# A change to a kernel

A Trainium2 kernel in Tile. Each change is traced through the code before it is run; then its result is given, and at the end why.

## The reference

~~~python
import jax, jax.numpy as jnp
from jax import lax
import numpy as np
D_MODEL = 1024
BATCH = 1
SEQ = 2048
DEPTH = 1
HEAD_DIM = 64
MIX_WIDTH = D_MODEL
FOX_HEADS = (MIX_WIDTH // 2) // HEAD_DIM
SWA_Q_HEADS = (MIX_WIDTH // 2) // HEAD_DIM
SWA_KV_HEADS = 2
SWA_GROUP = SWA_Q_HEADS // SWA_KV_HEADS
WINDOW = 128
Q_BLOCK = 128
ROPE_THETA = 10000.0
RMS_EPS = 1e-6
FOX_W = FOX_HEADS * HEAD_DIM
SWA_W = SWA_Q_HEADS * HEAD_DIM
SWA_KV_W = SWA_KV_HEADS * HEAD_DIM
IN_SIZES = (FOX_W, FOX_W, FOX_W, FOX_HEADS, FOX_W, SWA_W, SWA_KV_W, SWA_KV_W, SWA_W)
IN_WIDTH = FOX_W * 4 + FOX_HEADS + SWA_W * 2 + SWA_KV_W * 2
kernel_name = "hybrid_fox_swa_sink_parallel_heads"
def rms_norm(x, g):
    xf = x.astype(jnp.float32)
    y = xf * lax.rsqrt(jnp.mean(xf * xf, axis=-1, keepdims=True) + RMS_EPS)
    return (y * g.astype(jnp.float32)).astype(x.dtype)
def rope(x, positions):
    half = HEAD_DIM // 2
    inv_freq = ROPE_THETA ** (-jnp.arange(half, dtype=jnp.float32) / half)
    ang = positions.astype(jnp.float32)[..., None] * inv_freq
    cos = jnp.cos(ang)[:, :, None, :]
    sin = jnp.sin(ang)[:, :, None, :]
    xf = x.astype(jnp.float32)
    x1, x2 = xf[..., :half], xf[..., half:]
    return jnp.concatenate([x1 * cos - x2 * sin, x2 * cos + x1 * sin], axis=-1).astype(x.dtype)
def forgetting_attention(q, k, v, f_logit):
    B, S, H, d = q.shape
    nb = S // Q_BLOCK
    cum = jnp.cumsum(jax.nn.log_sigmoid(f_logit.astype(jnp.float32)), axis=1)
    cum = cum.transpose(0, 2, 1)
    kh = k.transpose(0, 2, 1, 3)
    vh = v.transpose(0, 2, 1, 3)
    q_blocks = q.transpose(0, 2, 1, 3).reshape(B, H, nb, Q_BLOCK, d).transpose(2, 0, 1, 3, 4)
    c_blocks = cum.reshape(B, H, nb, Q_BLOCK).transpose(2, 0, 1, 3)
    key_pos = jnp.arange(S)
    scale = d ** -0.5
    def one_block(args):
        qb, cb, n = args
        s = jnp.einsum('bhqd,bhkd->bhqk', qb, kh, preferred_element_type=jnp.float32) * scale
        s = s + cb[..., None] - cum[:, :, None, :]
        q_pos = n * Q_BLOCK + jnp.arange(Q_BLOCK)
        causal = key_pos[None, :] <= q_pos[:, None]
        s = jnp.where(causal, s, -jnp.inf)
        p = jax.nn.softmax(s, axis=-1)
        return jnp.einsum('bhqk,bhkd->bhqd', p.astype(vh.dtype), vh)
    out = lax.map(one_block, (q_blocks, c_blocks, jnp.arange(nb)))
    return out.transpose(1, 0, 3, 2, 4).reshape(B, S, H * d)
def sliding_window_sink_attention(q, k, v, sinks):
    B, S, _, d = q.shape
    nb = S // Q_BLOCK
    qb = q.reshape(B, nb, Q_BLOCK, SWA_KV_HEADS, SWA_GROUP, d)
    def with_prev(t):
        t = t.reshape(B, nb, Q_BLOCK, SWA_KV_HEADS, d)
        prev = jnp.pad(t[:, :-1], ((0, 0), (1, 0), (0, 0), (0, 0), (0, 0)))
        return jnp.concatenate([prev, t], axis=2)
    kk, vv = with_prev(k), with_prev(v)
    s = jnp.einsum('bnqhgd,bnshd->bnhgqs', qb, kk, preferred_element_type=jnp.float32) * (d ** -0.5)
    i = jnp.arange(Q_BLOCK)[:, None]
    j = jnp.arange(2 * Q_BLOCK)[None, :]
    rel = i + Q_BLOCK - j
    band = (rel >= 0) & (rel < WINDOW)
    valid_blk = (jnp.arange(nb)[:, None, None] > 0) | (j[None] >= Q_BLOCK)
    mask = band[None] & valid_blk
    s = jnp.where(mask[None, :, None, None], s, -jnp.inf)
    sink = jnp.broadcast_to(
        sinks.astype(jnp.float32).reshape(SWA_KV_HEADS, SWA_GROUP)[None, None, :, :, None, None],
        s.shape[:-1] + (1,))
    p = jax.nn.softmax(jnp.concatenate([s, sink], axis=-1), axis=-1)[..., :-1]
    out = jnp.einsum('bnhgqs,bnshd->bnqhgd', p.astype(vv.dtype), vv)
    return out.reshape(B, S, SWA_Q_HEADS * d)
def setup_inputs(seed: int = 0) -> dict:
    key = jax.random.key(seed)
    ks = jax.random.split(key, 12)
    x = jax.random.normal(ks[0], (BATCH, SEQ, D_MODEL), jnp.float32)
    c = jax.random.normal(ks[1], (BATCH, D_MODEL), jnp.float32)
    positions = jnp.broadcast_to(jnp.arange(SEQ, dtype=jnp.int32)[None, :], (BATCH, SEQ))
    w_ada = jax.random.normal(ks[2], (DEPTH, D_MODEL, 3 * D_MODEL), jnp.float32) * (0.5 * D_MODEL ** -0.5)
    b_ada = jax.random.normal(ks[3], (DEPTH, 3 * D_MODEL), jnp.float32) * 0.02
    g_pre = 1.0 + 0.1 * jax.random.normal(ks[4], (DEPTH, D_MODEL), jnp.float32)
    w_in = jax.random.normal(ks[5], (DEPTH, D_MODEL, IN_WIDTH), jnp.float32) * D_MODEL ** -0.5
    b_fgate = jax.random.uniform(ks[6], (DEPTH, FOX_HEADS), jnp.float32, 1.0, 4.0)
    sinks = jax.random.normal(ks[7], (DEPTH, SWA_Q_HEADS), jnp.float32)
    w_out = jax.random.normal(ks[8], (DEPTH, MIX_WIDTH, D_MODEL), jnp.float32) * MIX_WIDTH ** -0.5
    g_post = 1.0 + 0.1 * jax.random.normal(ks[9], (DEPTH, D_MODEL), jnp.float32)
    return {"x": x, "c": c, "positions": positions, "w_ada": w_ada, "b_ada": b_ada,
            "g_pre": g_pre, "w_in": w_in, "b_fgate": b_fgate, "sinks": sinks,
            "w_out": w_out, "g_post": g_post}
def reference(x, c, positions, w_ada, b_ada, g_pre, w_in, b_fgate, sinks, w_out, g_post):
    B, S, _ = x.shape
    split_points = [int(v) for v in np.cumsum(IN_SIZES)[:-1]]
    for l in range(DEPTH):
        mod = jax.nn.silu(c) @ w_ada[l] + b_ada[l]
        shift, scale, gate = jnp.split(mod, 3, axis=-1)
        h = rms_norm(x, g_pre[l]) * (1.0 + scale[:, None, :]) + shift[:, None, :]
        proj = h @ w_in[l]
        qa, ka, va, fa, za, qb, kb, vb, zb = jnp.split(proj, split_points, axis=-1)
        oa = forgetting_attention(
            qa.reshape(B, S, FOX_HEADS, HEAD_DIM),
            ka.reshape(B, S, FOX_HEADS, HEAD_DIM),
            va.reshape(B, S, FOX_HEADS, HEAD_DIM),
            fa + b_fgate[l])
        oa = oa * jax.nn.silu(za)
        qb = rope(qb.reshape(B, S, SWA_Q_HEADS, HEAD_DIM), positions)
        kb = rope(kb.reshape(B, S, SWA_KV_HEADS, HEAD_DIM), positions)
        ob = sliding_window_sink_attention(qb, kb, vb.reshape(B, S, SWA_KV_HEADS, HEAD_DIM), sinks[l])
        ob = ob * jax.nn.silu(zb)
        y = jnp.concatenate([oa, ob], axis=-1) @ w_out[l]
        x = x + gate[:, None, :] * rms_norm(y, g_post[l])
    return x
_drawn_inputs = setup_inputs
def setup_inputs(seed=0):
    import zlib
    import numpy as np
    out = dict(_drawn_inputs(seed))
    spreads = {}
    factors = {'sinks': 8.0}
    for name, (base, spread) in spreads.items():
        noise = np.random.default_rng([zlib.crc32(name.encode()), seed]).standard_normal(out[name].shape)
        drawn = base * np.exp(spread * noise) if base else spread * noise
        out[name] = __import__('jax').numpy.asarray(drawn.astype(out[name].dtype))
    for name, factor in factors.items():
        out[name] = (out[name] * factor).astype(out[name].dtype)
    return out
~~~

## The kernel

This version passes the check below. Parts that the changes do not touch are left out, as marked.

~~~python
import math
from contextlib import ExitStack
import concourse.bass as bass
import concourse.tile as tile
from concourse import mybir
from concourse.bass_isa import ReduceOp
from concourse.masks import make_identity
from concourse._compat import with_exitstack
F32 = mybir.dt.float32
F16 = mybir.dt.float16
BF16 = mybir.dt.bfloat16
I16 = mybir.dt.int16
# ... lines 13 to 16 left out
P = 128
S = 2048
D = 1024
KT = D // P
NB = S // P
CH = 512
# ... lines 23 to 54 left out
):
    nc = tc.nc
    V, A, G, PE, SP = nc.vector, nc.scalar, nc.gpsimd, nc.tensor, nc.sync
# ... lines 58 to 66 left out
    const = ctx.enter_context(tc.tile_pool(name="const", bufs=1))
# ... lines 68 to 119 left out
    def early_pool(name, bufs):
        return early.enter_context(tc.tile_pool(name=name, bufs=bufs, side="right", reuse_waits="tile"))
# ... lines 122 to 134 left out
    dmaskT = const.tile([P, P], BF16, name="dmaskT")
# ... lines 136 to 179 left out
    def w_load(key, pieces, eng=None):
# ... lines 181 to 183 left out
        for col0, n in pieces:
            (eng or G).dma_start(raw[:, :, o:o + n], w_in0[:, col0:col0 + n].rearrange("(k p) n -> p k n", p=P))
            o += n
        wq[key] = [raw]
    def w_max(key):
# ... lines 189 to 192 left out
        G.dma_start(md[:], mx[:])
        wq[key].append(md)
    def w_back(key):
        mxr = mxp.tile([P, P], F32, tag="mxr", name="mxr")
        G.dma_start(mxr[:], wq[key].pop().rearrange("p o -> (p o)").partition_broadcast(P))
# ... lines 198 to 238 left out
    def o_store(on, pool, ci, rows_, cols_, eng, lag):
# ... lines 240 to 242 left out
        u0, u1 = rows_.start // P, rows_.stop // P
        oh = pool.tile([P, u1 - u0, 2, on.shape[-1]], F16, tag="oh", name="oh")
        def low():
            V.tensor_tensor(oh[:, :, 1], on, oh[:, :, 0], op=ALU.subtract)
            eng.dma_start(o_d[ci][u0:u1, :, :, cols_].rearrange("u n p c -> p (u n) c"),
                          oh[:].rearrange("p u n c -> p (u n) c"))
        after(lag, lambda: A.activation(oh[:, :, 0], on, AF.Copy))
        after(lag + 1, low)
# ... lines 251 to 300 left out
    def value_units(p, ci, vt):
        st_ = {}
        def unit(n_):
# ... lines 304 to 311 left out
            if n_ % 8 == 7:
# ... lines 313 to 316 left out
                def low():
                    for t in range(2):
                        V.scalar_tensor_tensor(lo[:, t], pv4[:, t], PS_SCALE, hi[:, t],
                                               op0=ALU.mult, op1=ALU.subtract)
                    release(st_[m])
                after(2, low)
        return [lambda n=n: unit(n) for n in range(16)]
    def evac_z(kt, key, ci):
        def evac(ps, free):
            t = op_.tile([P, CH], F32, tag="tz", name="tz")
            def mul():
                V.scalar_tensor_tensor(t[:], t[:], 1.0, ps, op0=ALU.add, op1=ALU.mult)
                free()
                G.dma_start(z_d[kt, :, ci * CH:(ci + 1) * CH], t[:])
# ... lines 331 to 340 left out
    def squares(ci, us=range(4)):
        if ci not in rstd:
# ... lines 343 to 346 left out
    def root(ci):
        ss, rst = rstd[ci]
        rsqrt_mean(rst, ss[:], 4, G if ci else None)
    def normal(ci, us=range(4)):
# ... lines 351 to 356 left out
    def turn(ci, k, px=None):
# ... lines 358 to 381 left out
    st = start.enter_context(tc.tile_pool(name="start", bufs=1, reuse_waits="tile"))
    wad = start.enter_context(tc.tile_pool(name="wad", bufs=8, reuse_waits="tile"))
    with tc.manual_schedule():
        rows = st.tile([P, P], F32, name="rows")
        posi = st.tile([P, CH], I32, name="posi")
        ifr = st.tile([P, 1], F32, name="ifr")
# ... lines 388 to 405 left out
        G.dma_start(snk[:], sinks[0].partition_broadcast(P))
        G.dma_start(bfg[:], b_fgate[0].partition_broadcast(P))
# ... lines 408 to 410 left out
        cols = st.tile([P, 40], F32, name="cols")
        V.tensor_copy(cols[:], bk[0][:, :40])
        th = st.tile([P, KT], F32, name="th")
        A.activation(th[:], cols[:, 0:8], AF.Tanh, scale=0.5)
        hc = st.tile([P, KT], F32, name="hc")
        V.tensor_scalar(hc[:], cols[:, 0:8], 0.5, None, op0=ALU.mult)
        V.scalar_tensor_tensor(sil[:], th[:], 1.0, hc[:], op0=ALU.add, op1=ALU.mult)
        silb = st.tile([P, KT, P], F32, name="silb")
        V.tensor_copy(silb[:], sil[:].unsqueeze(2).broadcast_to([P, KT, P]))
        pm = {1: [ps_x.tile([P, CH], F32, tag="x", name="pm") for _ in range(2)], 0: [bk[1], bk[2]]}
        acc = [st.tile([P, D], F32, name=f"acc{n}") for n in range(2)]
# ... lines 422 to 434 left out
        def ada_col(half, dst):
            for n in range(2):
                dg = acc[half][:, n * CH:(n + 1) * CH].rearrange("p (k n) -> p k n", k=4)
                V.tensor_tensor(dg, pm[half][n][:].rearrange("p (k n) -> p k n", k=4),
                                ident[:].unsqueeze(1).broadcast_to([P, 4, P]), op=ALU.mult)
                V.tensor_reduce(dst[:, 4 * n:4 * n + 4], dg, axis=AX.X, op=ALU.add)
        zero = st.tile([P, P], F32, name="zero")
        V.memset(zero[:], 0.0)
        dm32 = st.tile([P, P], F32, name="dm32")
        G.affine_select(dm32[:], zero[:], [[-1, P]], ALU.is_ge, NEG, base=0, channel_multiplier=1)
        dm32t = st.tile([P, P], F32, name="dm32t")
        G.affine_select(dm32t[:], zero[:], [[1, P]], ALU.is_ge, NEG, base=0, channel_multiplier=-1)
        G.affine_select(triu[:], ones[:], [[1, P]], ALU.is_ge, 0.0, base=0, channel_multiplier=-1)
        ang = st.tile([P, CH], F32, name="ang")
        kh = st.tile([P, CH], F32, name="kh")
        kl = st.tile([P, CH], F32, name="kl")
# ... lines 451 to 479 left out
        A.activation(dmaskT[:], dm32t[:], AF.Copy)
        def col8(name):
            return st.tile([P, KT], F32, name=name)
# ... lines 483 to 496 left out
        mx3 = st.tile([P, 2], F32, name="mx3")
# ... lines 498 to 503 left out
        m3 = st.tile([2, 1], F32, name="m3")
        V.tensor_reduce(m3[:], bk[0][0:2, 0:P], axis=AX.X, op=ALU.max)
        dg3 = st.tile([2, 2], F32, name="dg3")
# ... lines 507 to 544 left out
        bmx = st.tile([P, 1], F32, name="bmx")
# ... lines 546 to 548 left out
        bm = st.tile([1, 1], F32, name="bm")
# ... lines 550 to 552 left out
        ipH = st.tile([P, 1], F32, name="ipH")
# ... lines 554 to 598 left out
        if (p, ci) not in va_made:
# ... lines 600 to 602 left out
    def swa_pool(name, bufs, **kw):
        return swa.enter_context(tc.tile_pool(name=name, bufs=bufs, reuse_waits="tile", **kw))
# ... lines 605 to 615 left out
    def evac_rope(ci, finish, pool):
        cols_ = slice(ci * CH, (ci + 1) * CH)
        def evac(ps, free):
# ... lines 619 to 621 left out
            stg = (pool or abp).tile([P, 2, CH], F16, tag="st", name="stb")
# ... lines 623 to 629 left out
            def low():
                V.tensor_tensor(stg[:, 1, :], qc[:], stg[:, 0, :], op=ALU.subtract)
                finish(stg)
# ... lines 633 to 639 left out
            after(9, low)
# ... lines 641 to 648 left out
    def vb_units(ci):
        st_ = {}
        def unit(n_):
# ... lines 652 to 660 left out
            if n_ % 4 == 3:
# ... lines 662 to 666 left out
                def low():
                    for h in range(2):
                        V.scalar_tensor_tensor(vb[:, t0:t0 + 2, h, 64:128], ps2[:, :, 64 * h:64 * h + 64], PS_SCALE,
                                               vb[:, t0:t0 + 2, h, 0:64], op0=ALU.mult, op1=ALU.subtract)
                    V.scalar_tensor_tensor(fl[:, t0:t0 + 2, :], ps2[:, :, P:VB], kf[:],
                                           bfg[:].unsqueeze(1).broadcast_to([P, 2, 8]), op0=ALU.mult, op1=ALU.add)
                    release(n)
                after(1, high)
                after(2, low)
        return [lambda n=n: unit(n) for n in range(8)]
    def gates():
# ... lines 678 to 686 left out
        def sums():
# ... lines 688 to 709 left out
            V.tensor_tensor(inn, inn, tot[:].unsqueeze(2).broadcast_to([P, 4, 4, 8]), op=ALU.add)
# ... lines 711 to 720 left out
    class Pair:
        def __init__(self, j, i):
            self.j, self.i, self.g = j, i, j // 2
            self.blocks = [(i + e, max(i + e - 1, 0), 1 + min(i + e, 1)) for e in range(2)]
        def scores(self):
            self.pss = ps_s.tile([P, 2, CH], F32, tag="s", name="pss")
            q = ab[self.j, self.i // 4]
            for e, (i, k0, nk) in enumerate(self.blocks):
# ... lines 729 to 734 left out
        def maxima(self):
# ... lines 736 to 739 left out
            V.copy_predicated(s4[:, :, :, P:2 * P], dmask[:].bitcast(I16).unsqueeze(1).unsqueeze(1).broadcast_to([P, 2, 2, P]),
                              s4[:, :, :, 0:P])
            V.tensor_copy(s4[:, :, :, P - 1:P], snd[key][:].unsqueeze(1).unsqueeze(3).broadcast_to([P, 2, 2, 1]))
# ... lines 743 to 754 left out
        def turn(self):
# ... lines 756 to 759 left out
            self.ptt = [ptp.tile([P, 2, 4, P], F16, tag=f"pt{b}", name="ptb") if even else
                        stp.tile([P, 2, CH], F16, tag="st", name="ptb") for b in range(2)]
# ... lines 762 to 764 left out
            def split():
# ... lines 766 to 769 left out
                for n in range(2):
                    G.affine_select(ptt[0][:, n], fold[:, n], [[0, 4], [-1, P]], ALU.is_ge, 0.0,
                                    base=-1, channel_multiplier=1)
                    G.affine_select(ptt[1][:, n], fold[:, n], [[0, 4], [1, P]], ALU.is_ge, 0.0,
                                    base=0, channel_multiplier=-1)
            after(1, split)
        def pv(self):
            j, i = self.j, self.i
            po = ps_pv.tile([P, 4, 64], F32, tag="pv", name="pob")
            for e, (i_, k0, nk) in enumerate(self.blocks):
# ... lines 780 to 785 left out
            def out_():
                on = onp.tile([P, 2, P], F32, tag="on", name="on")
                V.tensor_tensor(on[:].rearrange("p e (h d) -> p (e h) d", h=2), po[:],
                                self.rinv[:].unsqueeze(2).broadcast_to([P, 4, 64]), op=ALU.mult)
                o_store(on[:], onp, i // 4, slice((i % 4) * P, (i % 4 + 2) * P), slice((4 + j) * P, (5 + j) * P), G, 1)
# ... lines 791 to 842 left out
    for ci in range(NCH):
# ... lines 844 to 870 left out
    N_PRO = len(punits)
# ... lines 872 to 885 left out
    def evac_qk(hd, ci):
        cols_ = slice(ci * CH, (ci + 1) * CH)
        def evac(ps, free):
            T = Ts[hd % 2]
            stg = stp.tile([P, 2, CH], F16, tag="st", name="stq")
            def lo():
                V.scalar_tensor_tensor(stg[:, 1, :], ps, PS_SCALE, stg[:, 0, :], op0=ALU.mult, op1=ALU.subtract)
                free()
                SP.dma_start(T[0:64, 0:2, cols_], stg[0:64, 0, :].unsqueeze(1).broadcast_to([64, 2, CH]))
# ... lines 895 to 903 left out
        j, ci = hd // 2, 2 * (hd % 2) + n
        return proj_units(f"za{j}", ci, evac_z(j, f"za{j}", ci))
    for ci in range(NCH):
# ... lines 907 to 943 left out
    with swa_order:
# ... lines 945 to 954 left out
        base = N_PRO
# ... lines 956 to 961 left out
        for n, wd in enumerate(windows):
            goal = base + (N_SWA - base) * (n + 1) // NW
# ... lines 964 to 1007 left out
    def fox_pool(name, bufs, **kw):
        return fox.enter_context(tc.tile_pool(name=name, bufs=bufs, reuse_waits="tile", **kw))
# ... lines 1010 to 1026 left out
    def gate_load(k):
        gw[k] = gat.tile([P, D], F32, tag="gw", name=f"gw{k}")
        src = {KT: b_ada[0, 2 * D:3 * D].partition_broadcast(P), KT + 1: g_post[0].partition_broadcast(P)}
        G.dma_start(gw[k][:], src[k] if k in src else w_ada0[k * P:(k + 1) * P, 2 * D:3 * D])
# ... lines 1031 to 1044 left out
    def const_rows(n, eng):
        for slot, r0, r1 in ((0, 64, 66), (2, 66, 68), (0, 68, 69)):
            eng.dma_start(Ts[n][r0:r1, slot, :].rearrange("p (u q) -> p u q", q=P),
                          fx["crow"][r0:r1, :].unsqueeze(1).broadcast_to([r1 - r0, NB, P]))
    def ext_rows(cols, w, places):
        px = bk[bank()][:]
        PE.matmul(px[0:LW, 0:P], cols, identh[:], start=True, stop=True)
        rw = fxr.tile([48, P], F16, tag="rw", name="rw")
        def put():
            A.activation(rw[0:w, :], px[0:w, 0:P], AF.Copy)
            for c0, n, dst in places:
                SP.dma_start(dst, rw[c0:c0 + n, :])
        after(1, put)
    vt, lk, lq = fx["vt"], fx["lk"], fx["lq"]
    Ts = [fxq.tile([P, 4, S], F16, name=f"T{n}") for n in range(2)]
    def key_limbs(hd):
        cv = sm(NB, "a_cv")
        V.tensor_scalar(cv[:], csum[:, hd, :], isc[f"qk{hd}"][:], None, op0=ALU.mult)
        for col, x_, nx in ((0, XA, True), (1, XB, True), (2, XC, False)):
            lc = lk[:, NB * col:NB * col + NB]
            V.tensor_scalar(lc, cv[:], 1.0 / x_, None, op0=ALU.mult)
            if nx:
                cv2 = sm(NB, "a_cv")
                V.scalar_tensor_tensor(cv2[:], lc, -x_, cv[:], op0=ALU.mult, op1=ALU.add)
                cv = cv2
    def key_rows(hd):
        T = Ts[hd % 2]
        ext_rows(lk[:], 3 * NB,
                 [(0, 2 * NB, T[64:66, 2, :]), (2 * NB, NB, T[68:69, 2, :])])
    mxt = {}
    def max_units(hd, ci):
        T = Ts[hd % 2]
        def seg(u, pc):
            if (u, pc) == (0, 0):
                mxt[hd, ci] = sm(16, "a_m")
            m3 = mxt[hd, ci][:].rearrange("p (u c) -> p u c", u=4)
            i = 4 * ci + u
            w = CH if pc < ci else (u + 1) * P
            mx = bk[bank()][:]
            PE.matmul(mx[:, :w], T[0:XM, 0, i * P:(i + 1) * P], T[0:XM, 2, pc * CH:pc * CH + w],
                      start=True, stop=True)
            if pc < ci:
                V.tensor_reduce(m3[:, u, pc:pc + 1], mx[:, :w], axis=AX.X, op=ALU.max)
            else:
                V.tensor_tensor_reduce(mx[:, :w], mx[:, :w], cmask[:, CH - w:], scale=1.0, scalar=2 * NEG,
                                       op0=ALU.add, op1=ALU.max, accum_out=m3[:, u, pc:pc + 1])
        def rows():
            m3 = mxt.pop((hd, ci))[:].rearrange("p (u c) -> p u c", u=4)
            if ci:
                m4 = sm(4, "a_m4")
                V.tensor_reduce(m4[:], m3[:, :, 0:ci + 1], axis=AX.X, op=ALU.max)
                m4 = m4[:]
            else:
                m4 = m3[:, :, 0]
            lq_ = lq[ci % 2]
            V.tensor_scalar(lq_[:, 0:4], m4, -1.0 / XA, None, op0=ALU.mult)
            mr = sm(4, "a_mr")
            V.scalar_tensor_tensor(mr[:], lq_[:, 0:4], XA, m4, op0=ALU.mult, op1=ALU.add)
            V.tensor_scalar(lq_[:, 4:8], mr[:], -1.0 / XB, None, op0=ALU.mult)
        def ext():
            ext_rows(lq[ci % 2][:], 8,
                     [(0, 8, T[66:68, 0, ci * CH:(ci + 1) * CH])])
        us = [lambda u=u, pc=pc: seg(u, pc) for u in range(4) for pc in range(ci + 1)]
        us[-1] = lambda f=us[-1]: (f(), rows())
        return us, ext
    class Step:
        def __init__(self, hd, ci, blocks, first, last):
            self.hd, self.ci, self.first, self.last = hd, ci, first, last
            self.blocks, o = [], 0
            for b in blocks:
                u0 = max(0, b - 4 * ci)
                self.blocks.append((b, u0, o))
                o += CH - u0 * P
            self.w = o
        def scores(self):
            T, ci = Ts[self.hd % 2], self.ci
            self.st = ps_st.tile([P, 2 * CH], F32, tag="st", name="sta")
            for b, u0, o in self.blocks:
                w = CH - u0 * P
                kb_ = slice(b * P, (b + 1) * P)
# ... lines 1125 to 1134 stand in the diff
        def high(self):
            self.ph = fxh.tile([P, 2, 2 * CH], F16, tag="ph", name="pha")
# ... lines 1137 to 1142 stand in the diff
                self.po_[0] = ps_po.tile([P, 4, 65], F32, tag="po", name="poa")
            po = self.po_[0]
            for n, (b, u0, o) in enumerate(self.blocks):
                for u in range(u0, 4):
                    pq = slice(o + (u - u0) * P, o + (u - u0 + 1) * P)
                    PE.matmul(po[:, u, :], ph[:, 0, pq], vt[:, b, hd, 0:65],
                              start=(self.first and n == 0 and u == 0), stop=False)
                    PE.matmul(po[:, u, 0:64], ph[:, 0, pq], vt[:, b, hd, 65:VW], start=False, stop=False)
                    PE.matmul(po[:, u, :], ph[:, 1, pq], vt[:, b, hd, 0:65], start=False,
                              stop=(self.last and n == len(self.blocks) - 1))
            if self.last:
                rinv = sm(4, "a_ri")
                V.reciprocal(rinv[:], po[:, :, 64])
                on = op_.tile([P, 4, 64], F32, tag="ona", name="ona")
                V.tensor_tensor(on[:], po[:, :, 0:64], rinv[:].unsqueeze(2).broadcast_to([P, 4, 64]), op=ALU.mult)
                o_store(on[:], op_, self.ci, slice(0, CH), slice(hd * 64, (hd + 1) * 64), SP, 1 if hd == 7 else 2)
        po_ = {}
    steps = []
    for hd in range(8):
        for ci in range(NCH):
            bl = [[b, b + 1] for b in range(0, 4 * ci + 4, 2)]
            steps += [Step(hd, ci, b, n == 0, n == len(bl) - 1) for n, b in enumerate(bl)]
    NS = len(steps) // 8
    munits, ext = [], None
    for hd in range(8):
        for ci in range(NCH):
            us, ext2 = max_units(hd, ci)
            munits += us[:4] + ([ext] if ext else []) + us[4:]
            ext = ext2
    munits += [lambda: None, lambda: None, ext]
    M_HEAD, M_LEAD, PV_LAG = 44, 34, 2
    def w_slot(n):
        return oio["w"][:, n // KT, n % KT, :]
    def open_out():
        nonlocal op_, stp
        foxl.close()
        hpx.close()
        wo = foxo.enter_context(tc.tile_pool(name="wo", bufs=1, reuse_waits="tile"))
        op_ = foxo.enter_context(tc.tile_pool(name="opo", bufs=2, reuse_waits="tile"))
        stp = Quarters(fx["wv"].tile([P, 2, KT, 2 * P], F16, tag="whl", name="sv"))
        oio["w"] = wo.tile([P, 2, KT, D], F16, name="wohl")
        fm = sm(1, "w_p2")
        V.tensor_reduce(fm[:], fac8[:], axis=AX.X, op=ALU.max)
        V.reciprocal(fm[:], fm[:])
        V.tensor_tensor(ysc[:], wrt[:], fm[:], op=ALU.mult)
        V.tensor_scalar(wsc[:], fac8[:], ysc[:], None, op0=ALU.mult)
    w_raw, ozp = {}, None
    def w_out_load(m):
        k, cc = m % KT, slice((m // KT) * CH, (m // KT + 1) * CH)
        if m < KT:
            w_raw[m] = stp.tile([P, CH], F32, tag="st", name=f"wo{m}")
        else:
            w_raw[m] = hT[3][:, k // 4, 2 * (k % 4):2 * (k % 4) + 2, :].rearrange("p k n -> p (k n)").bitcast(F32)
        SP.dma_start(w_raw[m][:], w_out0[k * P:(k + 1) * P, cc])
    def xy(n):
        return hT[2][:, n // 2, 4 * (n % 2):4 * (n % 2) + 4, :].rearrange("p k n -> p (k n)").bitcast(F32)
    def w_out_split(m):
        k, cc = m % KT, slice((m // KT) * CH, (m // KT + 1) * CH)
        raw, hi = w_raw.pop(m), w_slot(k)[:, cc]
        A.activation(hi, raw[:], AF.Copy, scale=wsc[:, k:k + 1])
        V.scalar_tensor_tensor(w_slot(8 + k)[:, cc], raw[:], wsc[:, k:k + 1], hi, op0=ALU.mult, op1=ALU.subtract)
    oio = {}
    class Quarters:
        def __init__(self, whole):
            self.flat, self.n = whole[:].rearrange("p a k n -> p (a k n)"), 0
        def tile(self, shape, dtype, **kw):
            v = self.flat[:, self.n * HALF:(self.n + 1) * HALF]
            self.n = (self.n + 1) % 4
            if dtype == F32:
                return v.bitcast(F32)
            if dtype == BF16:
                v = v.bitcast(BF16)
            return v.rearrange("p (a b) -> p a b", a=shape[1])
    class Out:
        def __init__(self, t):
            self.t = t
        def load(self):
            t = self.t
            rows_ = slice(t * P, (t + 1) * P)
            n = t % 2 if t < 4 or t % 4 > 1 else 2 + t % 2
# ... lines 1223 to 1236 left out
        def turn(self, lag):
# ... lines 1238 to 1254 left out
            def squares_():
                junk = stp.tile([P, KT, P], BF16, tag="st", name="zj")
# ... lines 1257 to 1269 left out
        def last(self, k):
# ... lines 1271 to 1285 left out
            def evac():
                junk = stp.tile([P, 2, CH], BF16, tag="st", name="yj")
# ... lines 1288 to 1300 left out
        def product(self, n, k):
# ... lines 1302 to 1317 left out
            def evac():
                if n == 0:
                    self.y = xy(2 + self.t % 2)
                junk = stp.tile([P, 2, CH], BF16, tag="st", name="yj")
# ... lines 1322 to 1342 left out
    for t, n in [(0, 0), (1, 0), (0, 1), (1, 1)] + [(t, n) for t in range(2, NB) for n in range(2)]:
        start_.setdefault(t, len(ounits))
        for q in range(KT):
            ounits.append(lambda t=t, n=n, q=q: outs[t].product(n, q))
            nxt = {(0, 1): 2, (2, 0): 3}.get((t, n))
            if q == 2 and nxt:
                ounits.append(lambda nxt=nxt: outs[nxt].turn(4))
    N_IN = 4 * KT + 1
    oev[0], oev[KT] = [outs[2].load], [outs[3].load]
    for t in range(4, NB):
        if t > 5:
            oev.setdefault(start_[t - 4] + 1, []).append(outs[t].load)
        oev.setdefault(start_[t] - 22, []).append(lambda t=t: outs[t].turn(5))
    opos = [0]
    def ofill(n, each=None):
        for _ in range(n):
            for f in oev.pop(opos[0], []):
                f()
            ounits[opos[0]]()
            opos[0] += 1
            if each:
                each()
    with tc.manual_schedule():
        mi = 0
        V.memset(cmask[:], 0.0)
        V.tensor_copy(cmask[:, 3 * P:], dmask[:])
        const_rows(0, SP)
        const_rows(1, A)
        key_limbs(0)
        fill(4, tick)
        pw_ = bk[bank()][:, 0:1]
        PE.matmul(pw_, ones[:], wsum[:], start=True, stop=True)
        root_scale(wrt[:], pw_)
        limbs1, ahead = False, 0
        while pos[0] < N_V3 or mi < M_LEAD:
            fill(1)
            if mi >= M_LEAD - 20 and mi % 2:
                fill(1)
                ahead += 1
            if pos[0] == N_QK0 - 22:
                key_rows(0)
            if mi < M_LEAD and pos[0] >= N_QK0 - 12:
                munits[mi]()
                mi += 1
            if pos[0] >= N_V3 - 2 and not limbs1:
                key_limbs(1)
                limbs1 = True
            tick()
        for _ in range(3):
            tick()
        key_rows(1)
        steps[0].scores()
        p0 = pos[0] - ahead
        p_tot = N_LAST - p0
        w_at, opened = {}, False
        w_all = sum(s.w for s in steps[:7 * NS])
        w_acc = 0
        for s, stp_ in enumerate(steps):
            hd, r = divmod(s, NS)
            w_acc += stp_.w
            npn = p0 + min(p_tot, 14 + p_tot * w_acc // w_all) - pos[0]
            fil = fill
            if hd == 7 and r < 8:
                npn = N_LAST + (len(punits) - N_LAST) * (r + 1) // 8 - pos[0]
            if hd == 7 and r >= 8:
                npn, fil = N_IN * (r - 8) // (NS - 9) - opos[0], ofill
            m_goal = min(len(munits), M_LEAD + int(round((s + 1) * M_HEAD / NS)))
            todo = []
            nmn = m_goal - mi
            a = b = 0
            while a < npn or b < nmn:
                if b >= nmn or (a < npn and a * nmn <= b * npn):
                    todo.append(lambda: fil(1))
                    a += 1
                else:
                    todo.append(munits[mi + b])
                    b += 1
            mi = m_goal
            half = (len(todo) + 1) // 2
            if r == NS - 1 and hd + 2 < 8:
                key_limbs(hd + 2)
            stp_.exp32()
            tick()
            for m in w_at.get(s, []):
                w_out_split(m)
            for u in todo[:half]:
                u()
            stp_.high()
            stp_.low()
            if s + 1 < len(steps):
                steps[s + 1].scores()
            tick()
            for m in w_at.get(s + 3, []):
                w_out_load(m)
            if s >= PV_LAG:
                steps[s - PV_LAG].pv()
            for u in todo[half:]:
                u()
            if r == NS - 1 and hd + 2 < 8:
                key_rows(hd + 2)
            if not opened and pos[0] >= N_OPEN and (r >= 14 or not late):
                while late:
                    tick()
                open_out()
                opened = True
                here = list(range(s + 3, 7 * NS))[:KT]
                here += [7 * NS + n for n in (5, 6, 7, 8)][:KT - len(here)] + [7 * NS + n for n in range(9, 17)]
                w_at = {t: [m] for m, t in enumerate(here)}
                assert len(w_at) == 2 * KT
                w_out_load(0)
            if s == len(steps) - 2:
                outs[4].load()
                outs[5].load()
            if hd == 7 and r in (4, 6):
                outs[r // 2 - 2].load()
            if hd == 7 and r in (6, 8):
                outs[r // 2 - 3].turn(3)
            if s % 8 == 0 and s // 8 < KT + 2:
                gate_load(s // 8)
            if s % 8 == 6 and s // 8 < KT + 2:
                gate_use(s // 8)
        assert pos[0] == len(punits) and mi == len(munits) and opos[0] == N_IN and not events
        tick()
        for n in range(PV_LAG, 0, -1):
            steps[-n].pv()
        tick()
        tick()
        fxs.close()
        ozx = ExitStack()
        ozp = ozx.enter_context(tc.tile_pool(name="ozp", bufs=2, side="right", reuse_waits="tile"))
        ofill(len(ounits) - opos[0], tick2)
        for _ in range(4):
            tick()
    ozx.close()
    foxo.close()
    fox.close()
    bkx.close()
    right.close()
_INS = ["x", "c", "positions", "w_ada", "b_ada", "g_pre", "w_in", "b_fgate", "sinks", "w_out", "g_post"]
_OUTS = [((1, S, D), "float32")]
def kernel(**inputs):
    import numpy as _np
    import concourse.bacc as _bacc
    import concourse.tile as _tile
    from concourse import mybir as _mybir
    from concourse.bass_utils import run_bass_kernel_spmd as _run
    nc = _bacc.Bacc("TRN2", target_bir_lowering=False, num_devices=1, dynamic_dma_scratch_size=8192)
    arrays, args = {}, []
    for name in _INS:
        a = _np.ascontiguousarray(inputs[name])
        arrays[f"in_{name}_dram"] = a
        args.append(nc.dram_tensor(f"in_{name}_dram", a.shape, _mybir.dt.from_np(a.dtype), kind="ExternalInput").ap())
    freq = _np.array([[10000.0 ** (-(j % 32) / 32.0)] for j in range(P)], _np.float32)
    arrays["in_freq_dram"] = freq
    args.append(nc.dram_tensor("in_freq_dram", freq.shape, _mybir.dt.from_np(freq.dtype), kind="ExternalInput").ap())
    for i, (shape, dtype) in enumerate(_OUTS):
        dt = _mybir.dt.from_np(_np.dtype(dtype))
        args.append(nc.dram_tensor(f"out_{i}_dram", shape, dt, kind="ExternalOutput").ap())
    with _tile.TileContext(nc) as tc:
        hybrid_layer(tc, *args)
    r = _run(nc, [arrays], core_ids=[0])
    return r.results[0]["out_0_dram"]
~~~

## The check

Each version is built for the chip and then run in the instruction-level simulator with its race detector on. The run must end, and the outputs must be finite and agree with the reference within bounds. A version can fail by a data race, a semaphore race, a deadlock, NaN or inf, wrong values, a read of memory that it has not written, or a refusal by the build. The simulator fills memory that was never written with NaN and refuses most reads of bytes that still belong to an earlier tile. Tile gives a tile its slot at its first write; tiles of one tag take their slots in the order in which the code first writes them, while other ready work may be reordered; a deadlock over slots is found when the kernel is built.

## Change 1, to the kernel above

~~~diff
--- before.py
+++ after.py
@@ -1125,10 +1125,6 @@
                 qc = slice(ci * CH + u0 * P, (ci + 1) * CH)
                 PE.matmul(self.st[:, o:o + w], T[:, 3, kb_], T[:, 1, qc], start=True, stop=False)
                 PE.matmul(self.st[:, o:o + w], T[0:XR, 2, kb_], T[0:XR, 0, qc], start=False, stop=True)
-            b, u0, o = self.blocks[1]
-            if b >= 4 * ci:
-                d = self.st[:, 0:2 * o].rearrange("p (a c) -> p a c", a=2)[:, :, 0:P]
-                V.tensor_tensor(d, d, dmaskT[:].unsqueeze(1).broadcast_to([P, 2, P]), op=ALU.add)
         def exp32(self):
             self.p32 = fxp.tile([P, 2 * CH], F32, tag="p32", name="p32")
             A.activation(self.p32[:, :self.w], self.st[:, :self.w], AF.Exp, scale=scl[f"qk{self.hd}"][:], bias=lift[:])
@@ -1137,6 +1133,11 @@
             A.activation(self.ph[:, 0, :self.w], self.p32[:, :self.w], AF.Copy)
         def low(self):
             G.tensor_tensor(self.ph[:, 1, :self.w], self.p32[:, :self.w], self.ph[:, 0, :self.w], op=ALU.subtract)
+            b, u0, o = self.blocks[1]
+            if b >= 4 * self.ci:
+                for n in range(2):
+                    d = self.ph[:, n, 0:2 * o].rearrange("p (a c) -> p a c", a=2)[:, :, 0:P]
+                    G.affine_select(d, d, [[0, 2], [1, P]], ALU.is_ge, 0.0, base=0, channel_multiplier=-1)
         def pv(self):
             hd, ph = self.hd, self.ph
             if self.first:
~~~

### Trace

1. Hunks in order.
 - `scores`: the in-place PSUM add of `dmaskT` on `self.st` (tag "st" of `ps_st`) is removed for diagonal block pairs.
 - `exp32` and `high` keep their text, but now read unmasked scores.
 - `low`: two `G.affine_select` calls are added, n = 0 and 1, in place on `self.ph` (F16, `[P, 2, 2*CH]`, tag "ph"), with fill 0.0.
 No pool, tag or semaphore is added.

2. Geometry. Blocks come as `[b, b + 1]` with b even, so for ci = 0 the pairs are (0,1) and (2,3).
 - Pair (0,1): u0 = 0 and 1, offsets 0 and 512, w = 896. The view `0:1024` split in two gives columns 0..127 and 512..639.
 - Pair (2,3): u0 = 2 and 3, offsets 0 and 256, w = 384. The view covers 0..127 and 256..383.
 - ci = 3, last pair (14,15): u0 = 2 and 3, the same as (2,3).
 - ci = 3, middle pair (6,7): `b >= 4 * self.ci` is 7 >= 12, false, so nothing is masked; all those keys precede the queries.
 The selected columns all lie below w, and each is the first query tile of its block, the diagonal one. The unwritten columns 896..1023 are cut off by `[:, :, 0:P]`.

3. Is the direction right? Partition is the key and free column the query, from `T[:, 3, kb_]` stationary and `T[:, 1, qc]` moving. The predicate is query - key >= 0, kept; otherwise 0.0. That matches `dm32t`, built with `[[1, P]]` and `channel_multiplier=-1`, whose copy is `dmaskT`. The outer step 0 repeats the predicate for both blocks. The masked probabilities are exact zeros in both limbs.

4. Operand legality and order. `ph` is in SBUF, so GpSimd may touch it; the old operand in PSUM is gone. F16 output of `affine_select` already appears in `Pair.turn`. In place, each partition reads and writes its own bytes, and the Trainium skill's GPSIMD page gives core k its own 16 partitions in every instruction, so no other core's bytes are read. `low` reads `ph[:, 0]` before the select rewrites it, in traced order.

5. Does `pv` read before the select? `steps[s - PV_LAG].pv()` is traced two steps later, and Tile draws read-after-write edges from both selects to the matmuls. The removed V add took with it only the V-to-ACT wait on `st`; `exp32` still depends on the last `stop=True` matmul.

6. What values now pass through `exp32`? The row maximum subtracted through `lq` comes from `max_units`, where diagonal segments add `cmask`, a copy of `dmask`. So the shift is the maximum over causal keys only. A future key j > i can exceed it, and nothing caps it before `AF.Exp`.

7. By how much? The score carries -cum_j, and cum falls with position since each log-sigmoid is negative. For row 0 and key 127 of a diagonal block the excess is about the sum of 127 gate terms. `b_fgate` is uniform in 1..4, and the projection adds roughly unit noise or a little more. At bias 1.5 the mean term is about 0.3, giving near 35 to 40; at bias 3 it is about 0.08, giving near 10. The q·k part adds a few units.

8. Does F32 hold that? exp(40) is about 2e17, far below 3e38, so `p32` stays finite unless `lift` is huge; its value is left out.

9. Does F16 hold it? `high` copies `p32` into F16, whose largest finite value is 65504, about exp(11). exp(40) exceeds it by 12 orders. For `lift` to save this it would need to be near -29, which would push legitimate probabilities (exp of at most about 0) below F16's range and break the passing kernel. So `ph[:, 0]` receives inf at future keys for the low-bias heads.

10. Then `low` computes finite minus inf = -inf into `ph[:, 1]`. Only afterwards do the selects put 0.0 there. Does that repair the output? A select replaces rather than multiplies, so inf does not become NaN, and the matmuls would see zeros. The final output would be right. The overflow nevertheless stands in two written limbs on the way. The Trainium skill does not say whether an F16 conversion saturates; a saturating one would leave finite limbs.

11. Previously the mask was added before the exponential, so no F16 value overflowed. Other added load is at most two selects per diagonal pair on G; no slot cycle arises, since `ph` keeps its writers and readers.

12. Weighing: geometry, engine legality and ordering close. The remaining fault is the overflow in `high`, met at the first diagonal step of a head with strong forgetting, independent of schedule. The check counts inf on the way as a failure, so inf from the F16 copy is the forecast. The remaining chance of a pass rests on saturation, or on only the consumed values being judged, as the selects clear them.

Verdict before the run: it produces NaN or inf (chance of passing: 30 in 100).

### Result

The version produced NaN or inf.

~~~text
NonfiniteError: pha_7528 has 7281 nonfinite elements, 6.348528180803571%
~~~

## Trying a fix

Step 9 found it: `high` copies unmasked exponentials into F16. The message's 6.3485 % makes 7281 of 114688 elements, 128 × 896, one limb of pair (0,1) in `pha`. The repair must zero future keys before that copy; selecting on `p32` in F32 keeps the mask on GpSimd.

~~~diff
--- before.py
+++ after.py
@@ -1129,4 +1129,8 @@
             self.p32 = fxp.tile([P, 2 * CH], F32, tag="p32", name="p32")
             A.activation(self.p32[:, :self.w], self.st[:, :self.w], AF.Exp, scale=scl[f"qk{self.hd}"][:], bias=lift[:])
+            b, u0, o = self.blocks[1]
+            if b >= 4 * self.ci:
+                d = self.p32[:, 0:2 * o].rearrange("p (a c) -> p a c", a=2)[:, :, 0:P]
+                G.affine_select(d, d, [[0, 2], [1, P]], ALU.is_ge, 0.0, base=0, channel_multiplier=-1)
         def high(self):
             self.ph = fxh.tile([P, 2, 2 * CH], F16, tag="ph", name="pha")
@@ -1134,9 +1138,4 @@
         def low(self):
             G.tensor_tensor(self.ph[:, 1, :self.w], self.p32[:, :self.w], self.ph[:, 0, :self.w], op=ALU.subtract)
-            b, u0, o = self.blocks[1]
-            if b >= 4 * self.ci:
-                for n in range(2):
-                    d = self.ph[:, n, 0:2 * o].rearrange("p (a c) -> p a c", a=2)[:, :, 0:P]
-                    G.affine_select(d, d, [[0, 2], [1, P]], ALU.is_ge, 0.0, base=0, channel_multiplier=-1)
         def pv(self):
             hd, ph = self.hd, self.ph
~~~

`high` and `low` now read exact zeros at future keys, so both F16 limbs stay finite and `pv` sees the intended mask. The select works in place on written F32 columns and adds no tile. The remaining risk is `AF.Exp` itself: a head with bias near 1 could reach an exponent near 70 including a modest `lift`, against an F32 limit near 88. A large `lift` would narrow that margin, but a pass is likelier. Chance of passing: 83 in 100.

The patched version passed the check.

The pass confirms that zeroing future keys in `p32` before `high` cures the overflow, and that `AF.Exp` stayed finite in F32 on these inputs; the patched version was not run on a chip. The forecast's exponent near 70 is an estimate, and its remark on `lift` guesses at a left-out value. The count of 128 × 896 fits pair (0,1), but the first diagonal pair of every other `ci` has the same width, so the message alone does not name the pair. The mask stays on GpSimd, with one select instead of two. Given up: `high` on ScalarE now waits for that select. The printed code shows no other place to mend.

## Why change 1 failed

A maximum bounds an exponential only for the entries it covers. The shift in `lq` comes from causal scores alone, because `max_units` adds `cmask` on diagonal segments. Before the change, `dmaskT` was added in `scores`, so no future key reached the exponential unmasked.

On a chip the selects write 0.0 over those positions in both limbs before `pv` reads them, so likely only the checker objects. That was not run.

The trace in hindsight. The forecast was right; step 9, with steps 6 and 7, decided it.

Step 5 is false where it says that the removed add "took with it only the V-to-ACT wait on `st`". The V add also waited for the PE matmuls that wrote `self.st`, so that wait went too; the order from matmul to `exp32` remains.

Step 11 is false where it says that "`ph` keeps its writers and readers". The two selects are new readers and writers of `ph`, and the one for n = 0 rewrites the limb that only `high` wrote before. They are traced in `low`, before `pv` reads the tile.

Step 7 estimated the gate sums, and steps 8 and 9 argued around `lift`, whose value is left out. The pass of the patched version bears out step 8 for these inputs: the unmasked exponentials stay finite in F32.

The failing run settles the doubts in steps 10 and 12 for this kernel: in the simulator the F16 values did not all stay finite, and `pha` was judged, in `low` or before, although the selects would clear it later.

To carry over. When a mask moves from before an exponential to after it, check whether the subtracted maximum covers the masked entries, and whether each dtype written before the mask, F16 above all, can hold their exponentials.
